# A change to a kernel

A Trainium2 kernel in Tile. Each change is traced through the code before it is run; then its result is given, and at the end why.

## The inputs

From the reference program:

~~~python
D_MODEL = 1024
BATCH = 1
SEQ = 512
DEPTH = 2
ROPE_THETA = 10000.0
QBLOCK = 128
NORM_EPS = 1e-6
NEG_INF = -1e30
MLA_HEADS = 8
MLA_Q_LORA = 384
MLA_KV_LORA = 256
MLA_NOPE = 64
MLA_ROPE = 32
MLA_V = 64
SWA_HEADS = 8
SWA_KV_HEADS = 2
SWA_HD = 64
SWA_WINDOW = 128
DIFF_HEADS = 4
DIFF_HD = 64
FOX_HEADS = 8
FOX_HD = 64
FORGET_BIAS_MEAN = 3.0
EVEN_WIDTH = MLA_HEADS * MLA_V + SWA_HEADS * SWA_HD
ODD_WIDTH = DIFF_HEADS * 2 * DIFF_HD + FOX_HEADS * FOX_HD
EVEN_SPLITS = [MLA_Q_LORA, MLA_KV_LORA, MLA_ROPE, SWA_HEADS * SWA_HD,
               SWA_KV_HEADS * SWA_HD, SWA_KV_HEADS * SWA_HD, EVEN_WIDTH]
ODD_SPLITS = [DIFF_HEADS * 2 * DIFF_HD, DIFF_HEADS * 2 * DIFF_HD, DIFF_HEADS * 2 * DIFF_HD,
              FOX_HEADS * FOX_HD, FOX_HEADS * FOX_HD, FOX_HEADS * FOX_HD, FOX_HEADS, ODD_WIDTH]
EVEN_IN = sum(EVEN_SPLITS)
ODD_IN = sum(ODD_SPLITS)
N_MIXERS = 2
CONV_WIDTH = 31
HGRN_HEADS = 8
HGRN_DK = D_MODEL // HGRN_HEADS
CHUNK = 64
D_FF = 4 * D_MODEL
def setup_inputs(seed=0):
    out = dict(first_inputs(seed))
    for name, value in second_inputs(seed + 1).items():
        if name != "x":
            out[name + "_2"] = value
    return out
def setup_inputs(seed=0):
    import zlib
    import numpy as np
    out = dict(_drawn_inputs(seed))
    spreads = {}
    factors = {'b_ada': 2.865,
     'g_pre': 4.902,
     'g_post': 6.233,
     'ev_q_norm': 8.0,
     'ev_kv_norm': 8.0,
     'ev_sinks': 8.0,
     'od_subln': 34.402,
     'norm1_g_2': 4.009,
     'ada_b_2': 2.728,
     'conv_dw_b_2': 21.962,
     'conv_ln_g_2': 5.139,
     'conv_ln_b_2': 43.147,
     'hgrn_lb_logits_2': 8.0,
     'hgrn_gn_g_2': 6.204,
     'norm2_g_2': 4.842}
    for name, (base, spread) in spreads.items():
        noise = np.random.default_rng([zlib.crc32(name.encode()), seed]).standard_normal(out[name].shape)
        drawn = base * np.exp(spread * noise) if base else spread * noise
        out[name] = __import__('jax').numpy.asarray(drawn.astype(out[name].dtype))
    for name, factor in factors.items():
        out[name] = (out[name] * factor).astype(out[name].dtype)
    return out
~~~

## The kernel

This version passes the check below. Parts that the changes do not touch are left out, as marked.

~~~python
import math
from contextlib import ExitStack, contextmanager
import numpy as np
import concourse.bass as bass
import concourse.tile as tile
from concourse import mybir
F32 = mybir.dt.float32
F32R = mybir.dt.float32r
I32 = mybir.dt.int32
AF = mybir.ActivationFunctionType
ALU = mybir.AluOpType
PSUM = bass.MemoryType.PSUM
P = 128
D = 1024
T = 512
NTB = T // P
KC = D // P
EPS = 1e-6
BIG = 1e30
TERMS = ((0, 0), (0, 1), (1, 0))
C_ID = 0
C_CM = 128
C_SM = C_CM + 512
C_CH = C_SM + 256
C_SH = C_CH + 256
C_CR = C_SH + 256
C_SR = C_CR + 128
C_OH = C_SR + 128
C_N = C_OH + 8
LEVELS = (1, 2, 4, 8, 16, 32, 64, 128, 256)
def rope_np(seq, dim):
    inv = (np.float32(1) / (np.float32(10000.0) ** (np.arange(0, dim, 2, dtype=np.float32) / np.float32(dim)))).astype(np.float32)
    ang = np.arange(seq, dtype=np.float32)[:, None] * inv[None, :]
    return np.cos(ang).astype(np.float32), np.sin(ang).astype(np.float32)
def constants():
# ... lines 36 to 40 left out
    c[:, C_SM:C_SM + P] = np.where(j > i, 0.0, BIG)
    c[:, C_SM + P:C_SM + 2 * P] = np.where(j <= i, 0.0, BIG)
    for dim, oc, os in ((64, C_CH, C_SH), (32, C_CR, C_SR)):
        co, si = rope_np(T, dim)
        c2 = np.concatenate([co, co], 1).reshape(NTB, P, dim)
        s2 = np.concatenate([-si, si], 1).reshape(NTB, P, dim)
        c[:, oc:oc + NTB * dim] = c2.transpose(1, 0, 2).reshape(P, -1)
        c[:, os:os + NTB * dim] = s2.transpose(1, 0, 2).reshape(P, -1)
    for h in range(8):
        c[:, C_OH + h] = (np.arange(P) % 32 == h).astype(np.float32)
    m = np.zeros((P, 7, P), np.int32)
    for n, h in enumerate(LEVELS[:7]):
        m[:, n, :] = ((i // (2 * h) == j // (2 * h)) & (i // h != j // h)).astype(np.int32)
    return c, m.reshape(P, 7 * P)
def cap(base, off, dims):
    return bass.AP(tensor=base.tensor, offset=base.offset + off, ap=[list(base.ap[0])] + [list(d) for d in dims])
class K:
    def __init__(self, tc, h, es):
        self.tc, self.nc, self.h = tc, tc.nc, h
        nc = self.nc
        pool = lambda name, bufs=1, **kw: es.enter_context(tc.tile_pool(name=name, bufs=bufs, **kw))
        self.cp = pool("cp")
        self.wp = pool("wp")
        self.ap_ = pool("ap")
        self.rp = pool("rp")
        self.sp = pool("sp")
        self.ps = pool("ps", space=PSUM)
        self.dp = pool("dp", space=bass.MemoryType.DRAM)
        self.n = 0
        self.alts, self.turn = {}, {}
        self.cst = self.cp.tile([P, C_N], F32, name="cst")
        nc.scalar.dma_start(out=self.cst, in_=h["cst"])
        self.ident = self.cst[:, C_ID:C_ID + P]
        self.ones = self.cp.tile([P, P], F32, name="ones")
        nc.vector.memset(self.ones, 1.0)
        self.mhalf = self.cp.tile([P, 1], F32, name="mhalf")
        nc.vector.memset(self.mhalf, -0.5)
    def nm(self, s):
        self.n += 1
        return f"{s}_{self.n}"
    def scope(self, **bufs):
        @contextmanager
        def f():
            with self.tc.tile_pool(name=self.nm("wk"), bufs=1, reuse_waits="tile") as p:
                old = (getattr(self, "t4", None), getattr(self, "bufs", None))
                self.t4, self.bufs = p, bufs
                yield p
                self.t4, self.bufs = old
        return f()
    def work(self, tag, shape, dt=F32):
        return self.t4.tile(shape, dt, tag=tag, name=self.nm(tag), bufs=self.bufs[tag])
    def psum(self, tag):
        alts = self.alts.get(tag)
        if alts:
            self.turn[tag] = self.turn.get(tag, -1) + 1
            tag = alts[self.turn[tag] % len(alts)]
        bufs = 2
        return self.ps.tile([P, 512], F32, tag=tag, name=self.nm(tag), bufs=bufs)
    def tmp(self, dt=F32):
        return self.work("t4", [P, 1024], dt)
    def small(self, n=1, bufs=24):
        return self.sp.tile([P, 8], F32, tag="sm", name=self.nm("sm"), bufs=bufs)[:, :n]
    def act_tiles(self):
        hi = self.ap_.tile([P, KC, T], F32R, tag="hTh", name=self.nm("hTh"), bufs=1)
        lo = self.ap_.tile([P, KC, T], F32R, tag="hTl", name=self.nm("hTl"), bufs=1)
        return hi, lo
    def split(self, hi, lo, src, scale=None):
        nc = self.nc
        if scale is None:
            nc.scalar.copy(out=hi, in_=src)
            nc.vector.tensor_tensor(out=lo, in0=src, in1=hi.bitcast(F32), op=ALU.subtract)
        else:
            nc.scalar.activation(out=hi, in_=src, func=AF.Copy if isinstance(scale, float) else AF.Identity, scale=scale)
            nc.vector.scalar_tensor_tensor(out=lo, in0=src, scalar=scale, in1=hi.bitcast(F32), op0=ALU.mult, op1=ALU.subtract)
    def mm3(self, out, lt, rt, start, stop):
        for n, (a, b) in enumerate(TERMS):
            self.nc.tensor.matmul(out, lhsT=lt[a], rhs=rt[b], start=start and n == 0, stop=stop and n == 2)
    def wgran(self, w, k0, nk, c0, cw):
        n = nk * cw
        raw = self.wp.tile([P, 1024], F32, tag="raw", name=self.nm("raw"), bufs=4)
        self.nc.sync.dma_start(
            out=raw[:, :n].rearrange("p (k c) -> p k c", c=cw),
            in_=w[k0 * P:(k0 + nk) * P, c0:c0 + cw].rearrange("(k p) c -> p k c", p=P))
        hl = self.wp.tile([P, 2, 1024], F32R, tag="hl", name=self.nm("hl"), bufs=5)
        self.split(hl[:, 0, :n], hl[:, 1, :n], raw[:, :n])
        return hl[:, :, :n].rearrange("p a (k c) -> p a k c", c=cw)
    def wload(self, w, c0, cw, kc, gk=None):
        gk = gk or max(1, 1024 // cw)
        gs = []
        for k0 in range(0, kc, gk):
            nk = min(gk, kc - k0)
            g = self.wgran(w, k0, nk, c0, cw)
            gs += [(g, k) for k in range(nk)]
        return gs
    def gemm_x(self, act, w, c0, cw, kc, evac, tag="mm", subs=None):
        gs = self.wload(w, c0, cw, kc)
        subs = subs or [(0, cw)]
        for tb in range(NTB):
# ... lines 139 to 146 left out
            evac(tb, outs if len(subs) > 1 else outs[0])
    def gemm_w(self, act, w, c0, cw, kc, evac, tag="mm"):
        gs = self.wload(w, c0, cw, kc)
        for m in range((cw + P - 1) // P):
            ps = self.psum(tag)
            mw = min(P, cw - m * P)
            for k in range(kc):
                g, j = gs[k]
                self.mm3(ps[:mw], [g[:, a, j, m * P:m * P + mw] for a in range(2)],
                         [a[:, k, :] for a in act], k == 0, k == kc - 1)
            evac(m, ps)
    def rstd(self, ss, n, cols=1):
        nc = self.nc
        r = self.small(cols)
        nc.gpsimd.tensor_scalar(out=r, in0=ss, scalar1=1.0 / n, scalar2=EPS, op0=ALU.mult, op1=ALU.add)
        r2 = self.small(cols)
        nc.gpsimd.tensor_tensor(out=r2, in0=r, in1=self.mhalf.to_broadcast([P, cols]) if cols > 1 else self.mhalf, op=ALU.pow)
        return r2
    def cond(self, c):
        nc = self.nc
        row = self.sp.tile([8, P], F32, tag="crow", name=self.nm("crow"), bufs=1)
        nc.scalar.dma_start(out=row, in_=c.rearrange("o (k p) -> (o k) p", p=P))
        ps = self.psum("tp")
        nc.tensor.transpose(ps[:, :8], row, self.ident[:8, :8])
        col = self.cp.tile([P, 8], F32, name=self.nm("ccol"))
        nc.scalar.activation(out=col, in_=ps[:, :8], func=AF.Silu)
        return col
    def ada(self, ccol, w, b, c0, kind, g=None):
        nc = self.nc
        row = self.dp.tile([D], F32, name=self.nm("row"))
        for half in range(2):
            o0 = c0 + half * 512
            ps = self.psum("mm")
            arow = self.rp.tile([1, 512], F32, tag="arow", name=self.nm("arow"), bufs=2)
            nc.sync.dma_start(out=arow, in_=b[o0:o0 + 512].unsqueeze(0))
            for gk in range(4):
                raw = self.wp.tile([P, 1024], F32, tag="raw", name=self.nm("raw"), bufs=4)
                nc.sync.dma_start(out=raw.rearrange("p (k c) -> p k c", c=512),
                                  in_=w[gk * 256:(gk + 1) * 256, o0:o0 + 512].rearrange("(k p) c -> p k c", p=P))
                for k in range(2):
                    kk = gk * 2 + k
                    for j in range(4):
                        nc.tensor.matmul(ps[32 * j:32 * j + 1, :P], lhsT=ccol[:, kk:kk + 1],
                                         rhs=raw[:, k * 512 + j * P:k * 512 + (j + 1) * P],
                                         start=kk == 0, stop=kk == 7, tile_position=(0, 32 * j))
            for j in range(4):
                nc.vector.tensor_tensor(out=arow[:, j * P:(j + 1) * P], in0=ps[32 * j:32 * j + 1, :P],
                                        in1=arow[:, j * P:(j + 1) * P], op=ALU.add)
            if g is not None:
                gr = self.tmp()[:1, :512]
                nc.sync.dma_start(out=gr, in_=g[half * 512:(half + 1) * 512].unsqueeze(0))
                nc.vector.scalar_tensor_tensor(out=arow, in0=arow, scalar=1.0 if kind == "scale" else 0.0, in1=gr,
                                               op0=ALU.add, op1=ALU.mult)
            nc.sync.dma_start(out=row[half * 512:(half + 1) * 512].unsqueeze(0), in_=arow)
        return row
    def spread(self, row):
        t = self.work("rows", [P, D])
        self.nc.sync.dma_start(out=t, in_=row.partition_broadcast(P))
        return t
    def sumsq(self, src, junk):
        ss = self.small()
        self.nc.scalar.activation(out=junk, in_=src, func=AF.Square, accum_out=ss)
        return ss
    def to_T(self, act, tb, h):
        nc = self.nc
        for half in range(2):
            ps = self.psum("tp")
            for j in range(4):
                nc.tensor.transpose(ps[:, j * P:(j + 1) * P], h[:, (4 * half + j) * P:(4 * half + j + 1) * P], self.ident)
            v = ps.rearrange("p (j t) -> p j t", t=P)
            sl = lambda a: a[:, 4 * half:4 * half + 4, tb * P:(tb + 1) * P]
            self.split(sl(act[0]), sl(act[1]), v)
    def prenorm(self, act, tb, x, S, B):
        nc = self.nc
        h = self.tmp()
        r = self.rstd(self.sumsq(x, h), D)
        nc.vector.scalar_tensor_tensor(out=h, in0=x, scalar=r, in1=S, op0=ALU.mult, op1=ALU.mult)
        nc.gpsimd.tensor_tensor(out=h, in0=h, in1=B, op=ALU.add)
        self.to_T(act, tb, h)
    def rope(self, out, src, tb, nh, dim, co, so):
        nc = self.nc
        half = dim // 2
        cs = self.cst[:, co + tb * dim:co + (tb + 1) * dim]
        sn = self.cst[:, so + tb * dim:so + (tb + 1) * dim]
        hs = src.ap[1][0] if len(src.ap) == 3 else dim
        swap = cap(src, half, [(hs, nh), (-half, 2), (1, half)])
        u = self.tmp()[:, :nh * dim]
        nc.vector.tensor_tensor(out=u.rearrange("p (n t h) -> p n t h", t=2, h=half), in0=swap,
                                in1=cap(sn, 0, [(0, nh), (half, 2), (1, half)]), op=ALU.mult)
        nc.vector.tensor_tensor(out=out, in0=src, in1=cap(cs, 0, [(0, nh), (1, dim)]), op=ALU.mult)
        nc.gpsimd.tensor_tensor(out=out, in0=out, in1=u.rearrange("p (n d) -> p n d", d=dim), op=ALU.add)
    def softmax(self, ps, n, mask, init=BIG, sink=None, norm=True):
        nc = self.nc
        s = p = self.work("s", [P, 512])[:, :n]
        mn, sm, r = self.small(), self.small(), self.small()
        nc.vector.tensor_tensor_reduce(out=s, in0=ps[:, :n], in1=mask, scale=1.0, scalar=init,
# ... lines 243 to 255 left out
    def p_T(self, p, nb):
        ps = self.psum("tp")
        for b in range(nb):
            self.nc.tensor.transpose(ps[:, b * P:(b + 1) * P], p[:, b * P:(b + 1) * P], self.ident)
        t = self.work("pt", [P, 1024], F32R)
        hi, lo = t[:, :nb * P], t[:, 512:512 + nb * P]
        self.split(hi, lo, ps[:, :nb * P])
        return hi, lo
    def heads_T(self, src, n, sel, scale=None, tag="b4"):
        ps = self.psum("tp")
        for tb in range(NTB):
            self.nc.tensor.transpose(ps[:n, tb * P:(tb + 1) * P], sel(src, tb), self.ident)
        t = self.b4()
        self.split(t[:n, 0], t[:n, 1], ps[:n], scale)
        return t
    def b4(self):
        return self.work("b4", [P, 2, T], F32R)
    def pv(self, out, V, vc, vw, pts, q0, b0, nb):
        for b in range(nb):
            self.mm3(out[:vw, q0:q0 + P], [V[b0 + b][:, a, vc:vc + vw] for a in range(2)],
                     [p[:, b * P:(b + 1) * P] for p in pts], b == 0, b == nb - 1)
    def scores(self, rows, q, k, qb, k0, n, extra=None):
        ps = self.psum("sc")
        self.mm3(ps[:, :n], [q[rows, a, qb * P:(qb + 1) * P] for a in range(2)],
                 [k[rows, a, k0:k0 + n] for a in range(2)], True, extra is None)
        if extra is not None:
            A, Bh = extra
            self.nc.tensor.matmul(ps[:, :n], lhsT=A[:, qb * P:(qb + 1) * P], rhs=Bh[:, k0:k0 + n], start=False, stop=True)
        return ps
    def gate_chunk(self, ps, oc):
        nc = self.nc
        t = self.tmp()
        th, sg = t[:, :512], t[:, 512:]
        nc.scalar.activation(out=th, in_=ps, func=AF.Tanh, scale=0.5)
        nc.vector.scalar_tensor_tensor(out=sg, in0=th, scalar=1.0, in1=ps, op0=ALU.add, op1=ALU.mult)
        nc.vector.scalar_tensor_tensor(out=oc, in0=oc, scalar=0.5, in1=sg, op0=ALU.mult, op1=ALU.mult)
    def vec_cols(self):
        nc, h = self.nc, self.h
        rows = self.sp.tile([64, P], F32, tag="vrow", name="vrow", bufs=1)
        self.vc = self.cp.tile([P, 64], F32, name="vcols")
# ... lines 296 to 303 left out
        ps = self.psum("tp")
        nc.tensor.transpose(ps[:, :r], rows[:r], self.ident[:r, :r])
        nc.vector.tensor_copy(out=self.vc[:, :r], in_=ps[:, :r])
    def vcol(self, key, i):
        o = self.vo[key] + i
        return self.vc[:, o:o + 1]
    def out_first(self, o, w, xsrc, xdst, GG, S, B, act_out):
        nc = self.nc
        oT = self.act_tiles()
        for c in range(KC):
            self.split(oT[0][:, c], oT[1][:, c], o[:, c])
        ys, sss = {}, {}
        def ev0(tb, ps):
            y = self.tmp()
            ys[tb] = y
            sss[tb] = self.sumsq(ps, y[:, 512:])
            nc.scalar.copy(out=y[:, :512], in_=ps)
        self.gemm_x(oT, w, 0, 512, KC, ev0)
        nxt = {}
        def ev1(tb, ps):
            y = ys[tb]
            x = self.tmp()
            nc.scalar.dma_start(out=x, in_=xsrc[tb * P:(tb + 1) * P, :])
            s1 = self.sumsq(ps, y[:, 512:])
            ss = self.small()
            nc.vector.tensor_tensor(out=ss, in0=s1, in1=sss[tb], op=ALU.add)
            r = self.rstd(ss, D)
            nc.vector.scalar_tensor_tensor(out=y[:, 512:], in0=ps, scalar=r, in1=GG[:, 512:], op0=ALU.mult, op1=ALU.mult)
            nc.vector.scalar_tensor_tensor(out=y[:, :512], in0=y[:, :512], scalar=r, in1=GG[:, :512], op0=ALU.mult, op1=ALU.mult)
            nc.vector.tensor_tensor(out=x, in0=x, in1=y, op=ALU.add)
            nc.scalar.dma_start(out=xdst[tb * P:(tb + 1) * P, :], in_=x)
            nxt[tb] = x
            if tb == 0:
                nxt["act"] = act_out()
            self.prenorm(nxt["act"], tb, x, S, B)
        self.gemm_x(oT, w, 512, 512, KC, ev1)
        return nxt["act"]
    def even(self, act):
        nc, h = self.nc, self.h
        w = h["ev_w_in"][0]
        qk = self.dp.tile([T, 8, 192], F32, name="qk_e")
        sqd = self.dp.tile([T, 10, 64], F32, name="sq_e")
        lat = {}
        def ev_cq(tb, ps):
            t = self.tmp()
            lat[tb] = t
            ss = self.sumsq(ps[:, :384], t[:, :384])
            r = self.rstd(ss, 384)
            nc.scalar.activation(out=t[:, :384], in_=ps[:, :384], func=AF.Identity, scale=r)
        self.gemm_x(act, w, 0, 384, KC, ev_cq)
        def ev_ckv(tb, ps):
            t = lat[tb]
            ss = self.sumsq(ps[:, :256], t[:, 384:640])
            r = self.rstd(ss, 256)
            nc.scalar.activation(out=t[:, 384:640], in_=ps[:, :256], func=AF.Identity, scale=r)
            kr = t[:, 640:672]
            self.rope(kr.rearrange("p (n d) -> p n d", n=1), ps[:, 256:288].rearrange("p (n d) -> p n d", n=1), tb, 1, 32, C_CR, C_SR)
            nc.scalar.dma_start(out=qk[tb * P:(tb + 1) * P, :, 160:192], in_=cap(kr, 0, [(0, 8), (1, 32)]))
# ... lines 362 to 370 left out
            def __init__(self, ts, a):
                self.ts, self.a = ts, a
            def __getitem__(self, ix):
                _, k, t = ix
                return self.ts[k][:, self.a, t]
        V = [self.work("V", [P, 2, 512], F32R) for _ in range(NTB)]
        def ev_q(tb, pss):
            t = self.tmp()
            for g in range(2):
                v = pss[g][:, :384].rearrange("p (n d) -> p n d", d=96)
                tv = t[:, g * 384:(g + 1) * 384].rearrange("p (n d) -> p n d", d=96)
                nc.scalar.copy(out=tv[:, :, 0:64], in_=v[:, :, 0:64])
                self.rope(tv[:, :, 64:96], v[:, :, 64:96], tb, 4, 32, C_CR, C_SR)
            nc.scalar.dma_start(out=qk[tb * P:(tb + 1) * P, :, 0:96], in_=t[:, :768].rearrange("p (n d) -> p n d", d=96))
        self.gemm_x([L(cT[:3], 0), L(cT[:3], 1)], h["ev_w_uq"][0], 0, 768, 3, ev_q, subs=[(0, 384), (384, 384)])
        def ev_kv(tb, pss):
            t = self.tmp()
            for g in range(2):
                v = pss[g].rearrange("p (n d) -> p n d", d=128)
                nc.scalar.copy(out=t[:, g * 256:(g + 1) * 256].rearrange("p (n d) -> p n d", d=64), in_=v[:, :, 0:64])
                sl = lambda a: V[tb][:, a, g * 256:(g + 1) * 256].rearrange("p (n d) -> p n d", d=64)
                self.split(sl(0), sl(1), v[:, :, 64:128])
            nc.scalar.dma_start(out=qk[tb * P:(tb + 1) * P, :, 96:160], in_=t[:, :512].rearrange("p (n d) -> p n d", d=64))
        self.gemm_x([L(cT[3:], 0), L(cT[3:], 1)], h["ev_w_ukv"][0], 0, 1024, 2, ev_kv, subs=[(0, 512), (512, 512)])
        def ev_sq(tb, ps):
            t = self.tmp()[:, :512]
            self.rope(t.rearrange("p (n d) -> p n d", d=64), ps.rearrange("p (n d) -> p n d", d=64), tb, 8, 64, C_CH, C_SH)
            nc.scalar.dma_start(out=sqd[tb * P:(tb + 1) * P, 0:8, :], in_=t.rearrange("p (n d) -> p n d", d=64))
        SV = self.work("SV", [P, 2, NTB, P], F32R)
        def ev_sk(tb, ps):
            t = self.tmp()[:, :128]
            self.rope(t.rearrange("p (n d) -> p n d", d=64), ps[:, :128].rearrange("p (n d) -> p n d", d=64), tb, 2, 64, C_CH, C_SH)
            nc.scalar.dma_start(out=sqd[tb * P:(tb + 1) * P, 8:10, :], in_=t.rearrange("p (n d) -> p n d", d=64))
            self.split(SV[:, 0, tb], SV[:, 1, tb], ps[:, 128:256])
# ... lines 405 to 419 left out
        def gate(c, cw=256):
            def e(m, ps):
                self.gate_chunk(ps, o[:, c + m, :])
            self.gemm_w(act, w, 1440 + c * P, cw, KC, e)
# ... lines 424 to 465 left out
    def odd(self, act):
        nc, h = self.nc, self.h
        w = h["od_w_in"][0]
        dqk = self.dp.tile([T, 2, 512], F32, name="dqk")
        lam_init = 0.8 - 0.6 * math.exp(-0.3 * 1)
        def ev_rope(i):
            def e(tb, ps):
                t = self.tmp()[:, :512]
                self.rope(t.rearrange("p (n d) -> p n d", d=64), ps.rearrange("p (n d) -> p n d", d=64), tb, 8, 64, C_CH, C_SH)
                nc.scalar.dma_start(out=dqk[tb * P:(tb + 1) * P, i, :], in_=t)
            return e
        def ev_v(V):
            def e(tb, ps):
                V.append(self.work("V", [P, 2, 512], F32R))
                self.split(V[tb][:, 0], V[tb][:, 1], ps)
            return e
        lp = self.work("lp", [1, 4, 64], F32)
# ... lines 483 to 491 left out
        nlam = self.cp.tile([P, 1], F32, name="nlam")
        nc.gpsimd.partition_broadcast(nlam, nl[:1])
        sub = self.cp.tile([P, 1], F32, name="sub")
# ... lines 495 to 497 left out
        V = []
        self.gemm_x(act, w, 1024, 512, KC, ev_v(V))
        o = self.otile()
        A = self.work("foxA", [P, T], F32R)
# ... lines 502 to 550 left out
        def gate(c):
            def e(m, ps):
                self.gate_chunk(ps, o[:, c + m, :])
            self.gemm_w(act, w, 3080 + c * P, 256, KC, e)
# ... lines 555 to 567 left out
        def fqk(p2):
            res = [None] * 4
            def e(base, scale):
                def f(m, ps):
                    t = self.b4()
                    self.split(t[:, 0], t[:, 1], ps, scale)
                    res[base + m] = t
                return f
            self.gemm_w(act, w, 1536 + p2 * 256, 256, KC, e(0, -0.125))
            self.gemm_w(act, w, 2048 + p2 * 256, 256, KC, e(2, None))
            return res
# ... lines 579 to 594 left out
        return o
    def headnorm(self, out, pv, gcol):
        nc = self.nc
        t = self.tmp()
        nc.scalar.activation(out=t[:, :512], in_=pv, func=AF.Square)
        ps = self.psum("mm")
        nc.tensor.matmul(ps, lhsT=self.ones, rhs=t[:, :512], start=True, stop=True)
        l = t[:, 512:]
        nc.scalar.activation(out=l, in_=ps, func=AF.Ln, scale=1.0 / P, bias=self.epsc)
        nc.scalar.activation(out=l, in_=l, func=AF.Exp, scale=-0.5)
        nc.vector.scalar_tensor_tensor(out=out, in0=pv, scalar=gcol, in1=l, op0=ALU.mult, op1=ALU.mult)
    def acc_x(self, xr, G):
        nc = self.nc
        def make(n):
            def e(tb, ps):
                t = self.tmp()[:, :512]
                nc.vector.tensor_tensor(out=t, in0=ps, in1=G[:, n * 512:(n + 1) * 512], op=ALU.mult)
                xs = xr[tb][:, n * 512:(n + 1) * 512]
                nc.gpsimd.tensor_tensor(out=xs, in0=xs, in1=t, op=ALU.add)
            return e
        return make
    def mlp(self, act, w1, w2, xr, G, last):
        nc = self.nc
        mk = self.acc_x(xr, G)
        for q in range(4):
            hid = []
            def ev(m, ps):
                t = self.tmp()
                r, a = t[:, :512], t[:, 512:]
                nc.scalar.activation(out=r, in_=ps, func=AF.Relu)
                nc.gpsimd.tensor_tensor(out=a, in0=r, in1=r, op=ALU.mult)
                hl = self.work("hid", [P, 2, T], F32R)
                self.split(hl[:, 0], hl[:, 1], a)
                hid.append(hl)
# ... lines 629 to 631 left out
                def __init__(self, a):
                    self.a = a
                def __getitem__(self, ix):
                    _, k, t = ix
                    return hid[k][:, self.a, t]
# ... lines 637 to 641 left out
    def conv(self, act):
# ... lines 643 to 654 left out
            def ev_a(m, ps):
                pa[m] = self.tmp()
                nc.scalar.copy(out=pa[m][:, :512], in_=ps)
            self.gemm_w(act, w, c * P, 256, KC, ev_a)
            def ev_g(m, ps):
                t = pa[m]
                nc.scalar.activation(out=t[:, 512:], in_=ps, func=AF.Sigmoid)
                u = self.work("u", [P, T + 30], F32)
                nc.gpsimd.memset(u[:, :15], 0.0)
                nc.gpsimd.memset(u[:, T + 15:], 0.0)
                nc.gpsimd.tensor_tensor(out=u[:, 15:T + 15], in0=t[:, :512], in1=t[:, 512:], op=ALU.mult)
                cc = c + m
                yc = y[cc]
                nc.vector.tensor_scalar(out=yc, in0=u[:, 0:T], scalar1=dw[:, cc, 0:1], scalar2=self.vcol("conv_dw_b_2", cc),
                                        op0=ALU.mult, op1=ALU.add)
                for j in range(1, 31):
                    nc.vector.scalar_tensor_tensor(out=yc, in0=u[:, j:j + T], scalar=dw[:, cc, j:j + 1], in1=yc,
                                                   op0=ALU.mult, op1=ALU.add)
# ... lines 673 to 675 left out
        for tb in range(NTB):
            st = self.small(12 // 2 * 1, bufs=24) if False else self.sp.tile([P, 2, 6], F32, tag="bst", name=self.nm("bst"), bufs=2)
# ... lines 678 to 703 left out
    def otile(self):
        return self.xp.tile([P, KC, T], F32, tag="o", name=self.nm("o"), bufs=1)
    def olist(self):
        ts = [self.xp.tile([P, 2, T], F32, tag="xr", name=self.nm("ol"), bufs=4) for _ in range(4)]
        return [ts[c // 2][:, c % 2] for c in range(KC)]
    def hgrn(self, act):
        nc, h = self.nc, self.h
        w = h["hgrn_w_in_2"][0]
        masks = self.work("masks", [P, 7, P], I32)
        nc.scalar.dma_start(out=masks, in_=h["cmask"].rearrange("p (n k) -> p n k", k=P))
        l0 = self.vo["hgrn_lb_logits_2"]
        lo0, lo1 = self.vc[:, l0:l0 + 8], self.vc[:, l0 + 8:l0 + 16]
        lbt = self.cp.tile([P, 4, 8], F32, name="lbt")
# ... lines 717 to 727 left out
        om = self.cp.tile([P, 8], F32, name="om")
        nc.vector.tensor_scalar(out=om, in0=lb, scalar1=-1.0, scalar2=1.0, op0=ALU.mult, op1=ALU.add)
        o = self.olist()
        V = []
        def vload(g):
            V.clear()
            def e(tb, ps):
                V.append(self.work("V", [P, 2, 256], F32R))
                self.split(V[tb][:, 0], V[tb][:, 1], ps[:, :256])
            self.gemm_x(act, w, 3072 + g * 256, 256, KC, e)
        def head(hd):
            lbc, omc = lb[:, hd:hd + 1], om[:, hd:hd + 1]
            X = self.work("X", [P, 4, T], F32)
            F = self.tmp().rearrange("p (i t) -> p i t", i=2)
            tq = self.tmp()
            q, kk = tq[:, :512], tq[:, 512:]
            def ev_q(m, ps):
                nc.scalar.activation(out=kk, in_=ps, func=AF.Sigmoid)
                nc.vector.tensor_tensor(out=q, in0=ps, in1=kk, op=ALU.mult)
            def ev_z(i):
                def e(m, ps):
                    nc.scalar.activation(out=F[:, i], in_=ps, func=AF.Sigmoid)
                    nc.scalar.activation(out=X[:, 3 - i], in_=ps, func=AF.Sigmoid, scale=-1.0)
                    nc.vector.tensor_scalar(out=F[:, i], in0=F[:, i], scalar1=omc, scalar2=lbc, op0=ALU.mult, op1=ALU.add)
                return e
            self.gemm_w(act, w, hd * P, P, KC, ev_q)
            self.gemm_w(act, w, 1024 + hd * P, P, KC, ev_z(0))
            self.gemm_w(act, w, 2048 + hd * P, P, KC, ev_z(1))
            nc.vector.tensor_scalar(out=X[:, 2:4], in0=X[:, 2:4], scalar1=omc, scalar2=None, op0=ALU.mult)
            nc.vector.tensor_tensor(out=X[:, 0], in0=q, in1=F[:, 1], op=ALU.mult)
            nc.vector.tensor_tensor(out=X[:, 1], in0=q, in1=F[:, 0], op=ALU.mult)
            nc.gpsimd.tensor_tensor(out=kk, in0=X[:, 2], in1=X[:, 3], op=ALU.add)
            AT = self.work("AT", [P, 2, NTB, T], F32R)
            Ad = self.work("Ad", [P, T], F32)
            def operands(qs, ks):
                r = []
                for s in (qs, ks):
                    t = self.tmp(F32R)
                    hi, lo = t[:, :512], t[:, 512:]
                    if len(s.ap) == 4:
                        v = lambda a: a.rearrange("p (b two h) -> p b two h", two=2, h=s.ap[3][1])
                        nc.scalar.copy(out=v(hi), in_=s)
                        nc.vector.tensor_tensor(out=v(lo), in0=s, in1=v(hi.bitcast(F32)), op=ALU.subtract)
                    else:
                        self.split(hi, lo, s)
                    r.append((hi, lo))
                return r
            def prod(out, ops, s0, t0, tn):
                (qh, ql), (kh, kl) = ops
                s_, t_ = slice(s0, s0 + P), slice(t0, t0 + tn)
                self.mm3(out, [kh[:, s_], kl[:, s_]], [qh[:, t_], ql[:, t_]], True, True)
            def blocks(ops, f=lambda b: b):
                ps = self.psum("sc")
                for b in range(NTB):
                    prod(ps[:, b * P:(b + 1) * P], ops, b * P, f(b) * P, P)
                return ps
            nc.scalar.copy(out=Ad, in_=blocks(operands(q, kk)))
            Tt, tw = F, T
            for n, hh in enumerate(LEVELS):
                nb = T // (2 * hh)
                qs = cap(X[:, 0], 0, [(2 * hh, nb), (T + hh, 2), (1, hh)])
                ks = cap(X[:, 3], 0, [(2 * hh, nb), (hh - T, 2), (1, hh)])
                ops = operands(qs, ks)
                if hh < P:
                    ps = blocks(ops)
                    nc.vector.copy_predicated(out=Ad.rearrange("p (b k) -> p b k", k=P),
                                              mask=cap(masks[:, n], 0, [(0, NTB), (1, P)]),
                                              data=ps.rearrange("p (b k) -> p b k", k=P))
                elif hh == P:
                    ps = blocks(ops, lambda b: b ^ 1)
                    self.split(*[cap(AT[:, a], P, [(2 * (T + P), 2), (T - P, 2), (1, P)]) for a in range(2)],
                               ps.rearrange("p (i j k) -> p i j k", i=2, k=P))
                else:
                    for i in range(2):
                        ps = self.psum("sc")
                        for j in range(2):
                            prod(ps[:, j * 256:(j + 1) * 256], ops, (2 * i + j) * P, 256 * (1 - i), 256)
                        self.split(*[cap(AT[:, a], 2 * T * i + 256 * (1 - i), [(T, 2), (1, 256)]) for a in range(2)],
                                   ps.rearrange("p (j k) -> p j k", k=256))
                if hh < 256:
                    lt = cap(Tt, 0, [(Tt.ap[1][0], 2), (2, nb), (0, hh)])
                    xr = cap(X[:, 1], hh, [(T, 2), (2 * hh, nb), (1, hh)])
                    nc.vector.tensor_tensor(out=xr, in0=xr, in1=lt, op=ALU.mult)
                    rt = cap(Tt, Tt.ap[1][0] + 1, [(-Tt.ap[1][0], 2), (2, nb), (0, hh)])
                    xl = cap(X[:, 0], 0, [(3 * T, 2), (2 * hh, nb), (1, hh)])
                    nc.gpsimd.tensor_tensor(out=xl, in0=xl, in1=rt, op=ALU.mult)
                    Tn = self.work("Tt", [P, 2, 256], F32)
                    nw = tw // 2
                    nc.gpsimd.tensor_tensor(out=Tn[:, :, :nw], in0=cap(Tt, 0, [(Tt.ap[1][0], 2), (2, nw)]),
                                            in1=cap(Tt, 1, [(Tt.ap[1][0], 2), (2, nw)]), op=ALU.mult)
                    Tt, tw = Tn, nw
            self.split(*[cap(AT[:, a], 0, [(T + P, NTB), (1, P)]) for a in range(2)], Ad.rearrange("p (b k) -> p b k", k=P))
            pv = self.psum("pv")
            vc = (hd % 2) * P
            for sb in range(NTB):
                self.mm3(pv, [V[sb][:, a, vc:vc + P] for a in range(2)], [AT[:, a, sb] for a in range(2)], sb == 0, sb == NTB - 1)
            self.headnorm(o[hd], pv, self.vcol("hgrn_gn_g_2", hd))
            def ev_g(m, ps):
                t = self.tmp()
                sg, gs = t[:, :512], t[:, 512:]
                nc.scalar.activation(out=sg, in_=ps, func=AF.Sigmoid)
                nc.vector.tensor_tensor(out=gs, in0=ps, in1=sg, op=ALU.mult)
                nc.gpsimd.tensor_tensor(out=o[hd], in0=o[hd], in1=gs, op=ALU.mult)
# ... lines 831 to 836 left out
def build(tc, h, upto=99):
    nc = tc.nc
    with ExitStack() as es:
        k = K(tc, h, es)
        k.epsc = k.cp.tile([P, 1], F32, name="epsc")
        nc.vector.memset(k.epsc, EPS)
        x_in = h["x"][0]
        out = h["out"][0]
        x1 = k.dp.tile([T, D], F32, name="x1")
        x2 = k.dp.tile([T, D], F32, name="x2")
        x4 = k.dp.tile([T, D], F32, name="x4")
        wa, ba = h["w_ada"], h["b_ada"]
        wa2, ba2 = h["ada_w_2"], h["ada_b_2"]
        with k.scope(t4=10, rows=2):
# ... lines 851 to 861 left out
            k.nsink = k.cp.tile([P, 8], F32, name="nsink")
# ... lines 863 to 865 left out
            S, B = k.spread(rS), k.spread(rB)
# ... lines 867 to 869 left out
        def first(i, mixer, act, xsrc, xdst, wout, **bufs):
            with tc.tile_pool(name="xp", bufs=1, reuse_waits="tile") as k.xp:
                with k.scope(**bufs):
                    o = mixer(act)
                    rows = [k.ada(cc, wa[i], ba[i], 2048, "gatepost", h["g_post"][i])]
                    if i == 0:
                        rows += [k.ada(cc, wa[1], ba[1], 1024, "scale", h["g_pre"][1]),
                                 k.ada(cc, wa[1], ba[1], 0, "shift")]
                    else:
                        rows += [k.ada(cc2, wa2[0], ba2[0], 1024, "scale", h["norm1_g_2"][0]),
                                 k.ada(cc2, wa2[0], ba2[0], 0, "shift")]
                with k.scope(t4=12, rows=3):
                    GG, S, B = [k.spread(r) for r in rows]
                    return k.out_first(o, wout, xsrc, xdst, GG, S, B, k.act_tiles)
        act = first(0, k.even, act, x_in, out if upto == 1 else x1, h["ev_w_out"][0], t4=5, s=6, pt=4, b4=5, V=4, SV=1)
        if upto == 1:
            return
        act = first(1, k.odd, act, x1, out if upto == 2 else x2, h["od_w_out"][0], t4=4, s=6, pt=4, b4=5, V=4, foxA=1, foxB=1, foxBh=2, lp=1)
        if upto == 2:
            return
        def second(i, act, mixer, xsrc, **bufs):
            with k.scope(**bufs):
                o = mixer(act)
                rows = [k.ada(cc2, wa2[i], ba2[i], 2048, "gate"),
                        k.ada(cc2, wa2[i], ba2[i], 4096, "scale", h["norm2_g_2"][i]),
                        k.ada(cc2, wa2[i], ba2[i], 3072, "shift")]
            with k.scope(t4=12, rows=3):
                G, S, B = [k.spread(r) for r in rows]
                if i == 0:
                    oT = o
                else:
                    oT = k.act_tiles()
                    for c in range(KC):
                        k.split(oT[0][:, c], oT[1][:, c], o[c])
                xr = []
                for tb in range(NTB):
                    t = k.xp.tile([P, D], F32, tag="xr", name=k.nm("xr"), bufs=4)
                    nc.scalar.dma_start(out=t, in_=xsrc[tb * P:(tb + 1) * P, :])
                    xr.append(t)
                mk = k.acc_x(xr, G)
                w = h["conv_w_out_2" if i == 0 else "hgrn_w_out_2"][0]
                st = {}
                def fin(tb, ps):
                    mk(1)(tb, ps)
                    if tb == 0:
                        st["act"] = k.act_tiles()
                    k.prenorm(st["act"], tb, xr[tb], S, B)
                k.gemm_x(oT, w, 0, 512, KC, mk(0))
                k.gemm_x(oT, w, 512, 512, KC, fin)
            return st["act"], xr
        with tc.tile_pool(name="xp", bufs=1, reuse_waits="tile") as k.xp:
# ... lines 921 to 925 left out
            with k.scope(t4=7, hid=11, rows=3):
# ... lines 927 to 929 left out
                G, S, B = [k.spread(r) for r in rows]
                st = {}
                def last(tb):
                    nc.scalar.dma_start(out=(out if upto == 4 else x4)[tb * P:(tb + 1) * P, :], in_=xr[tb])
                    if tb == 0:
                        st["act"] = k.act_tiles()
                    k.prenorm(st["act"], tb, xr[tb], S, B)
                k.mlp(act, h["mlp_w1_2"][0], h["mlp_w2_2"][0], xr, G, last)
                act = st["act"]
            if upto == 4:
                return
        with tc.tile_pool(name="xp", bufs=1, reuse_waits="tile") as k.xp:
            act, xr = second(1, act, k.hgrn, x4, t4=9, masks=1, V=4, X=2, AT=1, Ad=2, Tt=2)
            if upto == 5:
                for tb in range(NTB):
                    nc.sync.dma_start(out=out[tb * P:(tb + 1) * P, :], in_=xr[tb])
                return
            with k.scope(t4=7, hid=11, rows=3):
                G = k.spread(k.ada(cc2, wa2[1], ba2[1], 5120, "gate"))
                fg = k.spread(h["final_g_2"])
                def last(tb):
                    t = k.tmp()
                    r = k.rstd(k.sumsq(xr[tb], t), D)
                    nc.vector.scalar_tensor_tensor(out=t, in0=xr[tb], scalar=r, in1=fg, op0=ALU.mult, op1=ALU.mult)
                    nc.scalar.dma_start(out=out[tb * P:(tb + 1) * P, :], in_=t)
                k.mlp(act, h["mlp_w1_2"][1], h["mlp_w2_2"][1], xr, G, last)
_INS = ["x", "c", "w_ada", "b_ada", "g_pre", "g_post", "ev_w_in", "ev_q_norm", "ev_kv_norm", "ev_w_uq", "ev_w_ukv",
# ... lines 957 to 960 left out
def kernel(**inputs):
# ... lines 962 to 966 left out
    for name in _INS + ["cst", "cmask"]:
# ... lines 968 to 970 left out
        args[name] = nc.dram_tensor(key, a.shape, mybir.dt.from_np(a.dtype), kind="ExternalInput").ap()
    args["out"] = nc.dram_tensor("out_0_dram", (1, T, D), F32, kind="ExternalOutput").ap()
# ... lines 973 to 977 left out
~~~

## The check

Each version is built for the chip and then run in the instruction-level simulator with its race detector on. The run must end, and the outputs must be finite and agree with the reference within bounds. A version can fail by a data race, a semaphore race, a deadlock, NaN or inf, wrong values, a read of memory that it has not written, or a refusal by the build. The simulator fills memory that was never written with NaN and refuses most reads of bytes that still belong to an earlier tile. Tile gives a tile its slot at its first write; tiles of one tag take their slots in the order in which the code first writes them, while other ready work may be reordered; a deadlock over slots is found when the kernel is built. The race detector takes semaphore waits and drains, with what follows from them, as order. Queue order serves between TensorE's matmuls and transposes, except in the row-tile case below; on another engine it does not order a compute instruction's write after an earlier compute instruction's read, whatever the distance. It also counts as data races, when nothing orders them, two engines on one PSUM bank and 32-partition quadrant, reads included; two matmuls from different row tiles of one tiling mode into one bank and quadrant; and two Pool instructions in which different Q7 cores both read or both write the same 16 partitions, the cores being counted from each operand's start partition. A wait on an engine's compute instruction covers its earlier compute instructions. Most reads of SBUF or PSUM bytes last written under another tensor's name are refused, padding included.

## Change 1, to the kernel above

~~~diff
--- before.py
+++ after.py
@@ -6,7 +6,7 @@
 from concourse import mybir
 F32 = mybir.dt.float32
 F32R = mybir.dt.float32r
-I32 = mybir.dt.int32
+U8 = mybir.dt.uint8
 AF = mybir.ActivationFunctionType
 ALU = mybir.AluOpType
 PSUM = bass.MemoryType.PSUM
@@ -48,12 +48,14 @@
         c[:, os:os + NTB * dim] = s2.transpose(1, 0, 2).reshape(P, -1)
     for h in range(8):
         c[:, C_OH + h] = (np.arange(P) % 32 == h).astype(np.float32)
-    m = np.zeros((P, 7, P), np.int32)
+    m = np.zeros((P, 7, P), np.uint8)
     for n, h in enumerate(LEVELS[:7]):
-        m[:, n, :] = ((i // (2 * h) == j // (2 * h)) & (i // h != j // h)).astype(np.int32)
+        m[:, n, :] = ((i // (2 * h) == j // (2 * h)) & (i // h != j // h)).astype(np.uint8)
     return c, m.reshape(P, 7 * P)
 def cap(base, off, dims):
     return bass.AP(tensor=base.tensor, offset=base.offset + off, ap=[list(base.ap[0])] + [list(d) for d in dims])
+def cap4(v, o):
+    return bass.AP(tensor=v.tensor, offset=v.offset + o, ap=[[P, 4], [0, 32], [1, P]])
 class K:
     def __init__(self, tc, h, es):
         self.tc, self.nc, self.h = tc, tc.nc, h
@@ -67,7 +69,7 @@
         self.ps = pool("ps", space=PSUM)
         self.dp = pool("dp", space=bass.MemoryType.DRAM)
         self.n = 0
-        self.alts, self.turn = {}, {}
+        self.alts, self.turn = {"hn": ["tq"], "lv": ["sc", "tp"]}, {}
         self.cst = self.cp.tile([P, C_N], F32, name="cst")
         nc.scalar.dma_start(out=self.cst, in_=h["cst"])
         self.ident = self.cst[:, C_ID:C_ID + P]
@@ -94,7 +96,7 @@
         if alts:
             self.turn[tag] = self.turn.get(tag, -1) + 1
             tag = alts[self.turn[tag] % len(alts)]
-        bufs = 2
+        bufs = {"mm": 2, "sc": 2, "tp": 2, "pv": 1, "tq": 1}[tag]
         return self.ps.tile([P, 512], F32, tag=tag, name=self.nm(tag), bufs=bufs)
     def tmp(self, dt=F32):
         return self.work("t4", [P, 1024], dt)
@@ -170,15 +172,17 @@
         nc.tensor.transpose(ps[:, :8], row, self.ident[:8, :8])
         col = self.cp.tile([P, 8], F32, name=self.nm("ccol"))
         nc.scalar.activation(out=col, in_=ps[:, :8], func=AF.Silu)
-        return col
+        rep = self.cp.tile([P, 8, 32], F32, name=self.nm("crep"))
+        nc.vector.tensor_copy(out=rep, in_=cap(col, 0, [(1, 8), (0, 32)]))
+        return rep
     def ada(self, ccol, w, b, c0, kind, g=None):
         nc = self.nc
         row = self.dp.tile([D], F32, name=self.nm("row"))
         for half in range(2):
             o0 = c0 + half * 512
             ps = self.psum("mm")
-            arow = self.rp.tile([1, 512], F32, tag="arow", name=self.nm("arow"), bufs=2)
-            nc.sync.dma_start(out=arow, in_=b[o0:o0 + 512].unsqueeze(0))
+            arow = self.rp.tile([P, P], F32, tag="arow", name=self.nm("arow"), bufs=2)
+            nc.sync.dma_start(out=arow, in_=cap4(b, o0))
             for gk in range(4):
                 raw = self.wp.tile([P, 1024], F32, tag="raw", name=self.nm("raw"), bufs=4)
                 nc.sync.dma_start(out=raw.rearrange("p (k c) -> p k c", c=512),
@@ -186,18 +190,17 @@
                 for k in range(2):
                     kk = gk * 2 + k
                     for j in range(4):
-                        nc.tensor.matmul(ps[32 * j:32 * j + 1, :P], lhsT=ccol[:, kk:kk + 1],
+                        nc.tensor.matmul(ps[32 * j:32 * j + 32, :P], lhsT=ccol[:, kk],
                                          rhs=raw[:, k * 512 + j * P:k * 512 + (j + 1) * P],
                                          start=kk == 0, stop=kk == 7, tile_position=(0, 32 * j))
-            for j in range(4):
-                nc.vector.tensor_tensor(out=arow[:, j * P:(j + 1) * P], in0=ps[32 * j:32 * j + 1, :P],
-                                        in1=arow[:, j * P:(j + 1) * P], op=ALU.add)
+            nc.vector.tensor_tensor(out=arow, in0=ps[:, :P], in1=arow, op=ALU.add)
             if g is not None:
-                gr = self.tmp()[:1, :512]
-                nc.sync.dma_start(out=gr, in_=g[half * 512:(half + 1) * 512].unsqueeze(0))
+                gr = self.rp.tile([P, P], F32, tag="gr", name=self.nm("gr"), bufs=2)
+                nc.sync.dma_start(out=gr, in_=cap4(g, half * 512))
                 nc.vector.scalar_tensor_tensor(out=arow, in0=arow, scalar=1.0 if kind == "scale" else 0.0, in1=gr,
                                                op0=ALU.add, op1=ALU.mult)
-            nc.sync.dma_start(out=row[half * 512:(half + 1) * 512].unsqueeze(0), in_=arow)
+            for j in range(4):
+                nc.sync.dma_start(out=row[half * 512 + j * P:half * 512 + (j + 1) * P].unsqueeze(0), in_=arow[32 * j:32 * j + 1])
         return row
     def spread(self, row):
         t = self.work("rows", [P, D])
@@ -262,7 +265,7 @@
         self.split(hi, lo, ps[:, :nb * P])
         return hi, lo
     def heads_T(self, src, n, sel, scale=None, tag="b4"):
-        ps = self.psum("tp")
+        ps = self.psum("tq")
         for tb in range(NTB):
             self.nc.tensor.transpose(ps[:n, tb * P:(tb + 1) * P], sel(src, tb), self.ident)
         t = self.b4()
@@ -284,7 +287,7 @@
         return ps
     def gate_chunk(self, ps, oc):
         nc = self.nc
-        t = self.tmp()
+        t = self.work("gt", [P, 1024])
         th, sg = t[:, :512], t[:, 512:]
         nc.scalar.activation(out=th, in_=ps, func=AF.Tanh, scale=0.5)
         nc.vector.scalar_tensor_tensor(out=sg, in0=th, scalar=1.0, in1=ps, op0=ALU.add, op1=ALU.mult)
@@ -595,9 +598,9 @@
         return o
     def headnorm(self, out, pv, gcol):
         nc = self.nc
-        t = self.tmp()
+        t = self.work("hn", [P, 1024])
         nc.scalar.activation(out=t[:, :512], in_=pv, func=AF.Square)
-        ps = self.psum("mm")
+        ps = self.psum("hn")
         nc.tensor.matmul(ps, lhsT=self.ones, rhs=t[:, :512], start=True, stop=True)
         l = t[:, 512:]
         nc.scalar.activation(out=l, in_=ps, func=AF.Ln, scale=1.0 / P, bias=self.epsc)
@@ -709,7 +712,7 @@
     def hgrn(self, act):
         nc, h = self.nc, self.h
         w = h["hgrn_w_in_2"][0]
-        masks = self.work("masks", [P, 7, P], I32)
+        masks = self.work("masks", [P, 7, P], U8)
         nc.scalar.dma_start(out=masks, in_=h["cmask"].rearrange("p (n k) -> p n k", k=P))
         l0 = self.vo["hgrn_lb_logits_2"]
         lo0, lo1 = self.vc[:, l0:l0 + 8], self.vc[:, l0 + 8:l0 + 16]
@@ -738,9 +741,8 @@
         def head(hd):
             lbc, omc = lb[:, hd:hd + 1], om[:, hd:hd + 1]
             X = self.work("X", [P, 4, T], F32)
-            F = self.tmp().rearrange("p (i t) -> p i t", i=2)
-            tq = self.tmp()
-            q, kk = tq[:, :512], tq[:, 512:]
+            F = self.work("F", [P, 2, T])
+            q, kk = X[:, 0], X[:, 1]
             def ev_q(m, ps):
                 nc.scalar.activation(out=kk, in_=ps, func=AF.Sigmoid)
                 nc.vector.tensor_tensor(out=q, in0=ps, in1=kk, op=ALU.mult)
@@ -754,15 +756,13 @@
             self.gemm_w(act, w, 1024 + hd * P, P, KC, ev_z(0))
             self.gemm_w(act, w, 2048 + hd * P, P, KC, ev_z(1))
             nc.vector.tensor_scalar(out=X[:, 2:4], in0=X[:, 2:4], scalar1=omc, scalar2=None, op0=ALU.mult)
-            nc.vector.tensor_tensor(out=X[:, 0], in0=q, in1=F[:, 1], op=ALU.mult)
-            nc.vector.tensor_tensor(out=X[:, 1], in0=q, in1=F[:, 0], op=ALU.mult)
             nc.gpsimd.tensor_tensor(out=kk, in0=X[:, 2], in1=X[:, 3], op=ALU.add)
             AT = self.work("AT", [P, 2, NTB, T], F32R)
             Ad = self.work("Ad", [P, T], F32)
             def operands(qs, ks):
                 r = []
                 for s in (qs, ks):
-                    t = self.tmp(F32R)
+                    t = self.work("op", [P, 1024], F32R)
                     hi, lo = t[:, :512], t[:, 512:]
                     if len(s.ap) == 4:
                         v = lambda a: a.rearrange("p (b two h) -> p b two h", two=2, h=s.ap[3][1])
@@ -777,11 +777,13 @@
                 s_, t_ = slice(s0, s0 + P), slice(t0, t0 + tn)
                 self.mm3(out, [kh[:, s_], kl[:, s_]], [qh[:, t_], ql[:, t_]], True, True)
             def blocks(ops, f=lambda b: b):
-                ps = self.psum("sc")
+                ps = self.psum("lv")
                 for b in range(NTB):
                     prod(ps[:, b * P:(b + 1) * P], ops, b * P, f(b) * P, P)
                 return ps
             nc.scalar.copy(out=Ad, in_=blocks(operands(q, kk)))
+            nc.vector.tensor_tensor(out=X[:, 1], in0=q, in1=F[:, 0], op=ALU.mult)
+            nc.vector.tensor_tensor(out=X[:, 0], in0=q, in1=F[:, 1], op=ALU.mult)
             Tt, tw = F, T
             for n, hh in enumerate(LEVELS):
                 nb = T // (2 * hh)
@@ -799,7 +801,7 @@
                                ps.rearrange("p (i j k) -> p i j k", i=2, k=P))
                 else:
                     for i in range(2):
-                        ps = self.psum("sc")
+                        ps = self.psum("lv")
                         for j in range(2):
                             prod(ps[:, j * 256:(j + 1) * 256], ops, (2 * i + j) * P, 256 * (1 - i), 256)
                         self.split(*[cap(AT[:, a], 2 * T * i + 256 * (1 - i), [(T, 2), (1, 256)]) for a in range(2)],
@@ -823,7 +825,7 @@
                 self.mm3(pv, [V[sb][:, a, vc:vc + P] for a in range(2)], [AT[:, a, sb] for a in range(2)], sb == 0, sb == NTB - 1)
             self.headnorm(o[hd], pv, self.vcol("hgrn_gn_g_2", hd))
             def ev_g(m, ps):
-                t = self.tmp()
+                t = self.work("gt", [P, 1024])
                 sg, gs = t[:, :512], t[:, 512:]
                 nc.scalar.activation(out=sg, in_=ps, func=AF.Sigmoid)
                 nc.vector.tensor_tensor(out=gs, in0=ps, in1=sg, op=ALU.mult)
@@ -881,10 +883,10 @@
                 with k.scope(t4=12, rows=3):
                     GG, S, B = [k.spread(r) for r in rows]
                     return k.out_first(o, wout, xsrc, xdst, GG, S, B, k.act_tiles)
-        act = first(0, k.even, act, x_in, out if upto == 1 else x1, h["ev_w_out"][0], t4=5, s=6, pt=4, b4=5, V=4, SV=1)
+        act = first(0, k.even, act, x_in, out if upto == 1 else x1, h["ev_w_out"][0], t4=4, gt=1, s=6, pt=4, b4=5, V=4, SV=1)
         if upto == 1:
             return
-        act = first(1, k.odd, act, x1, out if upto == 2 else x2, h["od_w_out"][0], t4=4, s=6, pt=4, b4=5, V=4, foxA=1, foxB=1, foxBh=2, lp=1)
+        act = first(1, k.odd, act, x1, out if upto == 2 else x2, h["od_w_out"][0], t4=3, gt=1, hn=1, s=6, pt=4, b4=4, V=4, foxA=1, foxB=1, foxBh=2, lp=1)
         if upto == 2:
             return
         def second(i, act, mixer, xsrc, **bufs):
@@ -939,7 +941,7 @@
             if upto == 4:
                 return
         with tc.tile_pool(name="xp", bufs=1, reuse_waits="tile") as k.xp:
-            act, xr = second(1, act, k.hgrn, x4, t4=9, masks=1, V=4, X=2, AT=1, Ad=2, Tt=2)
+            act, xr = second(1, act, k.hgrn, x4, masks=1, V=4, X=2, F=2, op=6, hn=1, gt=1, AT=1, Ad=1, Tt=2)
             if upto == 5:
                 for tb in range(NTB):
                     nc.sync.dma_start(out=out[tb * P:(tb + 1) * P, :], in_=xr[tb])
~~~

### Trace

1. Hunks in order.
- `I32` becomes `U8`; `constants` builds the level masks as uint8.
- `cap4` is new: a DRAM pattern `[[P,4],[0,32],[1,P]]`.
- `alts` sends PSUM tag `hn` to `tq` and alternates `lv` over `sc`,`tp`; bufs become mm 2, sc 2, tp 2, pv 1, tq 1.
- `cond` returns `rep` `[P,8,32]`, 32 copies of each column.
- `ada`: `arow` becomes `[P,P]`, matmuls write 32 rows per column tile, one add replaces four, `gr` moves from `t4` to `rp`, and four DMAs write the row.
- `heads_T` takes PSUM `tq`; `gate_chunk` takes SBUF `gt`; `headnorm` takes SBUF `hn` and PSUM `hn`.
- `hgrn`: masks U8, `F` has its own tag, `q`,`kk` live in `X[:,0]`,`X[:,1]`, operands use tag `op`, the two products move after the diagonal block, `ev_g` uses `gt`.
- Scope bufs: even t4 5 to 4 plus gt=1; odd t4 4 to 3 plus gt=1, hn=1 and b4 5 to 4; hgrn drops t4 for F, op, hn, gt and has Ad=1.

2. PSUM total: 2+2+2+1+1 = 8 tiles of `[P,512]` F32, 2 KiB each. The Trainium skill gives 8 banks per partition, so the pool fits exactly. Previously every tag had two buffers, so at most four tags could have existed; the printed ones are `mm`, `sc`, `tp`, `pv`, all in the new dictionary. `hn` and `lv` are replaced before the lookup. Whether an unseen attention block holds two `pv` tiles at once is in left-out lines.

3. `ada`. For half 0, `matmul(ps[32*j:32*j+32, :P], lhsT=ccol[:, kk], ...)`: `lhsT` is `[128,32]`, `rhs` is `[128,128]`, output `[32,128]` on quadrant j. kk=0 starts four groups, each in its own quadrant; kk=7 ends them. The skill's clearing region is bank times written quadrants, so no group clears another. All 128 rows of `ps[:, :P]` are then written, and `ps + arow` reads only written rows. Row 32*j carries chunk j of the 512 outputs, and the four stores take exactly `arow[32*j:32*j+1]`.

4. `cap4(b, o0)`: partition group j reads `o0 + 128*j .. +127`, repeated 32 times, giving 4*32*128 = 16384 elements against `arow`'s 128*128 = 16384. Sources may repeat in a DMA. The source has three dims and the destination two; whether the builder accepts unequal dim lists of equal count is not settled by the printed lines. The values are right if it does. `gr` follows the same path, and its first write is the DMA before the vector read.

5. `rep`: `cap(col, 0, [(1,8),(0,32)])` reads `[P,8,32]` with a broadcast, partitions from dim 0. `col` is written by the Silu activation first. `ccol[:, kk]` is `[P,32]`, contiguous. Space: two conds give 2*1024 bytes more; `rp` goes from 2*2048 to 2*512+2*512, 2048 less. Balanced.

6. `hgrn` ordering. `ev_q` writes sigmoid into `X[:,1]`, then `q = ps*kk` into `X[:,0]`. `ev_z(0)` writes `X[:,3]` and `ev_z(1)` writes `X[:,2]`; neither touches q. The add overwrites `X[:,1]` with `X2+X3` after its last use as sigmoid. `blocks(operands(q, kk))` reads both. Then `X[:,1] = q*F[:,0]` is written before `X[:,0] = q*F[:,1]`, so q is still intact for the first product. Are the overwrites ordered against the operand reads? They share a tile, and Tile tracks write-after-read dependencies within it. The same final X contents result as before.

7. Tags in the hgrn scope: `op` 6 slots with two per call, `F` 2, `X` 2, `Ad` 1, `gt` 1, `hn` 1. A seventh `op` tile needs the first pair's matmuls done, which do not wait on it: LEVELS trip 0 uses tiles 3-4, trip 1 uses 5-6, trip 2 reuses 1-2 after the diagonal product. The last trip (256) is the tenth pair and again waits only for older products. Space: old t4 36864, masks 3584, Ad 4096 = 44544; new F 8192, op 24576, hn 4096, gt 4096, masks 896, Ad 2048 = 43904. It is smaller.

8. Even scope, `t4=4`. Who takes `t4` there? `ev_cq`: `t = self.tmp()`, `lat[tb] = t`, first written as the junk output of `self.sumsq(ps[:, :384], t[:, :384])`. `gemm_x` runs `for tb in range(NTB)` and calls `evac(tb, ...)`, so tb=0,1,2,3 give four tiles in four slots. They stay alive, because the second `gemm_x` calls `ev_ckv`, which does `t = lat[tb]` and writes `t[:, 384:640]` and `kr = t[:, 640:672]`.

9. First trip of `ev_ckv`, tb=0: `self.rope(kr..., ps[:, 256:288]..., tb, 1, 32, ...)`. Inside `rope` the line `u = self.tmp()[:, :nh * dim]` is unchanged and takes a fifth `t4` tile; its first write is the `nc.vector.tensor_tensor(out=u...)`. Could one of the four slots be free by then?
- lat[0]: `nc.gpsimd.tensor_tensor(out=out, in0=out, in1=u...)` writes its `kr` after reading `u`, and the DMA to `qk` reads `kr` after that. Its release depends on all accessors, so it follows `u`.
- lat[1], lat[2], lat[3]: their accesses come in trips tb=1,2,3 of `ev_ckv`. Each includes its own rope addition, whose `u` is a later `t4` tile. Tiles of one tag are first written in code order, so those `u` tiles come after the first one.
Every slot's release therefore waits on the first `u`, and the first `u` waits on a slot. That is a cycle.

10. Does the left-out part of `even` matter? Lines 362-370 follow the `qk` DMA and can only add later uses of lat; they cannot release a tile ahead of the printed rope addition. Before the change `t4=5` gave exactly four lat tiles plus one `u`. The new `gt=1` slot belongs to another tag and serves only `gate_chunk`, which comes later. Moving `gr` to `rp` relieves `ada`, also elsewhere. So nothing in the diff supplies the fifth slot.

11. Remaining places. Odd with t4=3: `ev_rope` needs `t` plus `u`, two tiles. With b4=4, `fqk` holds four in `res`; whether fox or diff needs a fifth is in left-out lines. Odd's space: t4 -4 KiB, gt +4, hn +4, b4 -4, unchanged. The uint8 mask of `copy_predicated` has the same 0/1 meaning; the Trainium skill does not say which mask dtypes are legal.

12. Weighing: the three-dim DMA source and the uint8 mask are open points of builder acceptance without a printed line against them. The even scope's slot cycle is certain on every schedule and is met when Tile allocates slots at build. The forecast is a deadlock on tag `t4` at the first `rope` of `ev_ckv`.

Verdict before the run: it deadlocks (chance of passing: 3 in 100).

### Result

The version deadlocked.

~~~text
DeadlockException: Deadlock detected!
Tile arow_853_3629 (needed by I-3630, InstDMACopy from kernel.py::185) is waiting for a slot of tag 'arow' of pool 'rp' (bufs=2); all of that tag's slots are held by arow_838_3526, arow_845_3577.
Tile gr_858_3672 (needed by I-3673, InstDMACopy from kernel.py::199) is waiting for a slot of tag 'gr' of pool 'rp' (bufs=2); all of that tag's slots are held by gr_843_3569, gr_850_3620.
Tile hl_146_809 (needed by I-810, InstTensorCopy from kernel.py::112) is waiting for a slot of tag 'hl' of pool 'wp' (bufs=5); all of that tag's slots are held by hl_102_592, hl_104_597, hl_106_602, hl_142_799, hl_144_804.
Tile t4_111_637 (needed by I-638, InstTensorTensor from kernel.py::237) is waiting for a slot of tag 't4' of pool 'wk_72' (bufs=4); all of that tag's slots are held by t4_82_483, t4_87_516, t4_92_549, t4_97_582.
Tile raw_221_1169 (needed by I-1170, InstDMACopy from kernel.py::123) is waiting for a slot of tag 'raw' of pool 'wp' (bufs=4); all of that tag's slots are held by raw_145_807, raw_167_940, raw_169_945, raw_219_1164.
Tile mm_117_679 (needed by I-680, InstMatmult from kernel.py::119) is waiting for a slot of tag 'mm' of pool 'ps' (bufs=2); all of that tag's slots are held by mm_107_605, mm_112_642.
If the tiles on a line above must be live at the same time, raise bufs= for their tag or give some of them another tag.
  line 975, in kernel: with tile.TileContext(nc) as tc:
~~~

## Trying a fix

Step 9 found this cycle: t4_111, waiting in InstTensorTensor, is rope's first u; t4_82, t4_87, t4_92 and t4_97 are the four lat tiles, which fill bufs=4. The hl, raw, mm, arow and gr lines are likely waits behind it. The u tile needs another slot.

~~~diff
--- before.py
+++ after.py
@@ -234,5 +234,5 @@
         hs = src.ap[1][0] if len(src.ap) == 3 else dim
         swap = cap(src, half, [(hs, nh), (-half, 2), (1, half)])
-        u = self.tmp()[:, :nh * dim]
+        u = self.work("gt", [P, 1024])[:, :nh * dim]
         nc.vector.tensor_tensor(out=u.rearrange("p (n t h) -> p n t h", t=2, h=half), in0=swap,
                                 in1=cap(sn, 0, [(0, nh), (half, 2), (1, half)]), op=ALU.mult)
~~~

Four t4 slots then hold the four lat tiles, and each u takes the gt slot, which its own addition frees without waiting for another tile. Even and odd, where the printed rope calls stand, both have gt=1, so no space is added; t4=5 would add 4 KiB where little seems free. The left-out attention lines may still want more t4, b4 or pv tiles, and the DMA pattern and the uint8 mask are untested. Chance of passing: 72 in 100.

The patched version passed the check.

The pass confirms that `u` needed a slot beyond the four that the `lat` tiles hold, and that one `gt` slot serves both `rope` and `gate_chunk`; the patched version was not run on a chip. The try's phrase "without waiting for another tile" holds for `ev_ckv`, whose output tile is already written. In `ev_sq`, `ev_sk` and `ev_rope` the output `t` gets its `t4` slot only at `rope`'s second multiply, after the first write of `u`, so the addition that frees `u` can wait for that slot. An earlier `t` in these loops gives its slot back after its own addition and its DMA, which do not wait for the later `u`, so no cycle arises there. The patch cures the fault and keeps every `bufs` value of the change. In exchange, successive `u` tiles and the gate's scratch take turns in one slot. `t4=5` in the even scope would also supply a slot, but it was not tried, and by the printed tile sizes its 4 KiB does not fit beside `gt=1` in about 208 KiB.

## Why change 1 failed

The deciding rule is that a slot returns only after all accesses to its tile, while tiles of one tag are first written in code order. It is a settled rule of Tile, applied to this code. The `lat` and `rope` lines also stand in the first kernel, where `t4=5` gave `u` the fifth slot.

On a chip. The build stops while the instructions are being ordered, so no program exists and nothing reaches a chip.

The trace in hindsight. The forecast was right. Steps 8 and 9 decided it: four tiles in four slots, then "takes a fifth `t4` tile". Step 10 ruled out relief from the left-out lines after the `qk` DMA, and the message and the patched version's pass bear this out.

The totals recount: 44544 against 43904 bytes in step 7, 16384 elements in step 4, ten operand pairs in step 7.

Steps 2 and 11 left the single `pv` bank, `b4=4` and the uint8 mask open, and step 4 the `cap4` source. The patched version keeps all of them, so the check accepts them there; they were not run on a chip. Step 5's count of two `cond` calls leans on left-out lines.

To carry over. When a change lowers a tag's `bufs`, count the tiles of that tag held across loops plus the scratch tiles that a helper such as `rope` must have live at the same time. Scratch tiles that each finish before the next is needed can share one slot, so four trips of `rope` need one, not four. Relief given to another user, such as moving `gate_chunk` to `gt`, frees nothing at a peak in which that user has no tile live.
